# A change to a kernel

A Trainium2 kernel in raw Bass. Each change is traced through the code before it is run; then its result is given, and at the end why.

## The inputs

From the reference program:

~~~python
D_MODEL = 1024
BATCH = 1
SEQ = 512
DEPTH = 2
EPS = 1e-6
D_FF = -(-8 * D_MODEL // (3 * 256)) * 256
POOL_WINDOWS = (2, 4, 8, 16)
POOL_WIDTH = D_MODEL // 2
POOL_GROUP = POOL_WIDTH // len(POOL_WINDOWS)
HGRN_HEADS = 4
HGRN_DK = 128
HGRN_DV = (D_MODEL // 2) // HGRN_HEADS
HGRN_CHUNK = 64
HGRN_KW = HGRN_HEADS * HGRN_DK
HGRN_VW = HGRN_HEADS * HGRN_DV
HYB_IN = POOL_WIDTH + 2 * HGRN_KW + 2 * HGRN_VW
HYB_OUT = POOL_WIDTH + HGRN_VW
DIL_GROUPS = ((128, 1), (512, 4), (2048, 16))
ATT_HEADS_PER_GROUP = 8
ATT_HEAD_DIM = 64
ATT_GROUP_WIDTH = ATT_HEADS_PER_GROUP * ATT_HEAD_DIM
N_ATT_HEADS = len(DIL_GROUPS) * ATT_HEADS_PER_GROUP
ATT_QKV = 3 * len(DIL_GROUPS) * ATT_GROUP_WIDTH
ATT_OUT = ATT_GROUP_WIDTH
REL_BUCKETS = 32
REL_MAX_DIST = 2048
N_HYB = (DEPTH + 1) // 2
N_ATT = DEPTH // 2
PLE_DIM = 256
Q_BLOCK = 128
RNN_WIDTH = 512
RNN_BLOCKS = 8
CONV_WIDTH = 4
LRU_C = 8.0
DSA_HEADS = 8
DSA_HEAD_DIM = 64
IDX_HEADS = 4
IDX_DIM = 64
DSA_TOPK_MAX = 256
def setup_inputs(seed=0):
    out = dict(first_inputs(seed))
    for name, value in second_inputs(seed + 1).items():
        if name != "x":
            out[name + "_2"] = value
    return out
def setup_inputs(seed=0):
    import zlib
    import numpy as np
    out = dict(_drawn_inputs(seed))
    spreads = {}
    factors = {'hy_conv_b_2': 7.761,
     'hy_ga_b_2': 8.0,
     'hy_gx_b_2': 8.0,
     'mla_q_norm_2': 8.0,
     'mla_kv_norm_2': 8.0}
    for name, (base, spread) in spreads.items():
        noise = np.random.default_rng([zlib.crc32(name.encode()), seed]).standard_normal(out[name].shape)
        drawn = base * np.exp(spread * noise) if base else spread * noise
        out[name] = __import__('jax').numpy.asarray(drawn.astype(out[name].dtype))
    for name, factor in factors.items():
        out[name] = (out[name] * factor).astype(out[name].dtype)
    return out
~~~

## The kernel

This version passes the check below. Parts that the changes do not touch are left out, as marked.

~~~python
from contextlib import ExitStack
import numpy as np
import concourse.bass as bass
from concourse import mybir
F32 = mybir.dt.float32
F32R = mybir.dt.float32r
ACT = mybir.ActivationFunctionType
ALU = mybir.AluOpType
AX_X = mybir.AxisListType.X
P = 128
T = 512
TT = T // P
D = 1024
DC = D // P
# ... lines 15 to 19 left out
LEVELS = (64, 32, 16, 8, 4, 2, 1)
# ... lines 21 to 52 left out
def _vec_columns():
    at = 0
    for name, n in (("c", DC), ("ada_b", 96), ("norm_pre", 4 * DC), ("norm_post", 4 * DC), ("pool_scale", 4),
                    ("out_norm", 1), ("conv_w", 16), ("conv_b", 4), ("ga_b", 4), ("gx_b", 4), ("lam", 4),
                    ("ln1_g", 16), ("ln1_b", 16), ("ln2_g", 16), ("ln2_b", 16), ("q_norm", 4), ("kv_norm", 2), ("poolw", 4 * P),
# ... lines 58 to 64 left out
    at = 0
# ... lines 66 to 108 left out
class Counts:
    def __init__(self):
        self.v = {}
    def up(self, sem, by=1):
        e, o = self.v.get(id(sem), (0, 0))
        self.v[id(sem)] = (e, o + by)
        return e + (o + by)
    def at(self, sem):
        e, o = self.v.get(id(sem), (0, 0))
        return e + o
    def loop(self, eng, rounds, per):
        return Loop(self, eng, rounds, per)
class Loop:
    def __init__(self, counts, eng, rounds, per):
        self.c, self.eng, self.rounds, self.per = counts, eng, rounds, per
    def __enter__(self):
        self.start = {q: self.c.at(q) for q in self.per}
        self.cm = self.eng.Fori(0, self.rounds)
        i = self.cm.__enter__()
        for q, by in self.per.items():
            self.c.v[id(q)] = (i * by + self.start[q], 0)
        self.others = {k: v for k, v in self.c.v.items() if k not in [id(q) for q in self.per]}
        return i
    def __exit__(self, *e):
# ... lines 133 to 135 left out
        for q, by in self.per.items():
            assert self.c.v[id(q)][1] == by, (q, self.c.v[id(q)][1], by)
            self.c.v[id(q)] = (0, self.start[q] + by * self.rounds)
        assert {k: v for k, v in self.c.v.items() if k not in [id(q) for q in self.per]} == self.others
        return r
def program(nc, a, out, stop):
    with ExitStack() as ctx:
# ... lines 143 to 154 left out
        hhi = sb("hhi", [P, DC, T], F32R)
        hlo = sb("hlo", [P, DC, T], F32R)
# ... lines 157 to 163 left out
        mods = sb("mods", [P, 4, 24])
        small = sb("small", [P, 48])
        sq = sb("sq", [P, 2, T])
        tmp = sb("tmp", [P, 2, T])
        rstd = sb("rstd", [P, T])
        acc_first, acc = (q.rearrange("p (a n) -> p a n", a=2) for q in (tmp[:, 0, :], rstd[:, :]))
# ... lines 170 to 178 left out
        def vec(name, i=0, n=1):
            at, _ = VEC[name]
            return vecs[:, at + i:at + i + n]
# ... lines 182 to 187 left out
        def hin(c):
            return hhi[:, c, :], hlo[:, c, :]
        zq = sb("zq", [P, 4, T], F32, sc0)
        zg = sb("zg", [P, 4, T], F32, sc0 + 8192)
        zb = sb("zb", [P, 4, T], F32, sc1)
        zk = sb("zk", [P, 4, T], F32, sc1 + 8192)
# ... lines 194 to 196 left out
        zqe = sb("zqe", [P, 2, T], F32, h_at + 4096)
        zke = sb("zke", [P, 2, T], F32, h_at + 8192)
# ... lines 199 to 244 left out
        s.ready = ctx.enter_context(nc.semaphore("ready"))
# ... lines 246 to 254 left out
        s.h_ok = ctx.enter_context(nc.semaphore("h_ok"))
        s.y_ok = ctx.enter_context(nc.semaphore("y_ok"))
        s.sa_ok = ctx.enter_context(nc.semaphore("sa_ok"))
        s.x_ok = ctx.enter_context(nc.semaphore("x_ok"))
        s.dv = ctx.enter_context(nc.semaphore("dv"))
# ... lines 260 to 266 left out
        s.dve_to_pe = ctx.enter_context(nc.semaphore("dve_to_pe"))
# ... lines 268 to 276 left out
        s.pr_ok = ctx.enter_context(nc.semaphore("pr_ok"))
        s.tr_mm = ctx.enter_context(nc.semaphore("tr_mm"))
        s.pt_a = ctx.enter_context(nc.semaphore("pt_a"))
        s.pt_d = ctx.enter_context(nc.semaphore("pt_d"))
        s.pv_mm = ctx.enter_context(nc.semaphore("pv_mm"))
        s.o_ok = ctx.enter_context(nc.semaphore("o_ok"))
        s.ot_mm = ctx.enter_context(nc.semaphore("ot_mm"))
        s.yt_ok = ctx.enter_context(nc.semaphore("yt_ok"))
        s.sa_free = ctx.enter_context(nc.semaphore("sa_free"))
        s.p_in = ctx.enter_context(nc.semaphore("p_in"))
        s.p_ok = ctx.enter_context(nc.semaphore("p_ok"))
# ... lines 288 to 293 stand in the diff
        LB = [ctx.enter_context(nc.psum_tensor(f"lin{i}", [P, T], F32)) for i in range(4)]
        B4, B5, B6, B7 = (ctx.enter_context(nc.psum_tensor(f"bank{i}", [P, T], F32)) for i in range(4, 8))
        scratch = nc.dram_tensor("bias_rows", (3, 8, P, BIAS_PITCH), F32, kind="Internal")
        def heads_pair(hp):
            steps = []
            for j in range(TT):
                for hh in range(2):
                    rows, w = slice(64 * hh, 64 * hh + 64), P * (j + 1)
                    lo = P * max(0, j - 1)
                    seg = [(0, lo, w), (1, 0, w), (2, 0, w)]
                    at, qks, adds, vs = 0, [], [], []
# ... lines 305 to 313 left out
        def sparse_steps():
            steps = []
            for j in range(TT):
                w, moff = P * (j + 1), P * (0, 0, 2, 5)[j]
                for h in range(DSA_H):
                    rows, i = slice(64 * (h % 2), 64 * (h % 2) + 64), len(steps)
# ... lines 320 to 326 left out
        def mla_steps(g):
            steps = []
            for j in range(TT):
                for h in range(4):
                    w, tj, i = P * (j + 1), slice(j * P, (j + 1) * P), len(steps)
# ... lines 332 to 345 left out
        def _(sp):
# ... lines 347 to 373 left out
            sp.wait_ge(s.x_ok, 8 * stop)
# ... lines 375 to 377 left out
        def _(pool):
# ... lines 379 to 383 left out
            nc.gpsimd.memset(small[:, 11:12], 0.0).then_inc(s.ready, 1)
            def low(slot, size):
                pool.wait_ge(s.whi_ok, n.up(s.whi_ok))
                nc.gpsimd.tensor_tensor(wlo[:, slot, 0:size], raw[:, slot, 0:size],
                                        whi[:, slot, 0:size].bitcast(F32), ALU.subtract).then_inc(s.wlo_ok, 1)
# ... lines 389 to 397 left out
        def _(pe):
# ... lines 399 to 426 left out
            def tok_unit(slot, tile0, kc, wid, col0, cols, xs):
                for t in range(TT):
                    bank_free()
                    dst = LB[(tile0 + t) % 4]
                    for c in range(kc):
                        at = c * wid + col0
                        hi, lo = xs(c)
                        tk = slice(t * P, (t + 1) * P)
# ... lines 435 to 437 left out
            def lin(units, xs, chunks=None, after=None):
                _, kc, w = plan[st.u]
                first = None if chunks is None else (chunks, n.at(chunks))
                for j in range(units):
# ... lines 442 to 447 left out
            def lin_loop(units, xs, chunks=None, after=None):
                _, kc, w = plan[st.u]
                step = 4 * P // w
                assert units % step == 0 and step % 2 == 0
# ... lines 452 to 455 left out
                with n.loop(pe, units // step, moved) as i:
# ... lines 457 to 459 left out
                st.u += units
                st.tile += units * (w // P)
# ... lines 462 to 480 left out
            def hgrn_mixer():
                switch(s.ev_a)
                lin(6, hin, s.h_ok, lambda t: ada_sum(t, 2 * t))
                for _ in range(2):
                    pe.wait_ge(s.wlo_ok, n.up(s.wlo_ok))
                    tok_unit(st.u % 2, st.tile, DC, 256, 0, 256, hin)
                    st.u, st.tile = st.u + 1, st.tile + 4
                lin(2, hin)
                for g in range(4):
                    pe.wait_ge(s.dve_to_pe, n.up(s.dve_to_pe))
                    pe.matmul((B4, B5)[g % 2][:, :], vec("poolw", g * P, P), zw[:, g % 2, :], start=True, stop=True)\
                        .then_inc(s.pe_to_dve, 1)
                for h in range(HGRN_H):
                    for l in range(len(LEVELS) + 1):
                        pe.wait_ge(s.dve_to_pe, n.up(s.dve_to_pe))
                        q_, k_ = (zqe[:, l % 2, :], zke[:, l % 2, :]) if l < len(LEVELS) else (zq[:, h, :], zk[:, h, :])
                        for t in range(TT):
                            tk = slice(t * P, (t + 1) * P)
                            mm = pe.matmul((B4, B5)[l % 2][:, tk], k_[:, tk], q_[:, tk], start=True, stop=True)
                        mm.then_inc(s.pe_to_dve, 1)
                    pe.wait_ge(s.dve_to_pe, n.up(s.dve_to_pe))
                    for t in range(TT):
                        tk = slice(t * P, (t + 1) * P)
                        mm = pe.transpose(B7[:, tk], zke[:, 0, tk], ident)
                    mm.then_inc(s.pe_to_act, 1)
                    pe.wait_ge(s.act_to_pe, n.up(s.act_to_pe))
                    hv = slice(h * P, (h + 1) * P)
# ... lines 508 to 510 left out
                    for t in range(TT):
                        tk = slice(t * P, (t + 1) * P)
                        if t == 1:
                            pe.wait_ge(s.dve_to_pe, n.up(s.dve_to_pe))
                        mm = pe.matmul(B6[:, tk], zv[:, t, hv], za[:, t, :], start=True, stop=(t == 0))
                        if t:
                            mm = pe.matmul(B6[:, tk], zs[:, t - 1, :], zqe[:, 1, tk], start=False, stop=True)
# ... lines 518 to 577 left out
            def dilated_mixer():
                switch(s.ev_a)
                for hp in range(4):
                    lin(3, hin, s.h_ok if hp == 0 else None)
                    for cols in (256, 128):
                        pe.wait_ge(s.wlo_ok, n.up(s.wlo_ok))
                        tok_unit(st.u % 2, st.tile, DC, cols, 0, cols, hin)
# ... lines 585 to 593 left out
            def sparse_mixer():
                switch(s.ev_a)
                lin(2, hin, s.h_ok)
                pe.wait_ge(s.wlo_ok, n.up(s.wlo_ok))
                tok_unit(st.u % 2, st.tile, DC, 128, 0, 128, hin)
                st.u, st.tile = st.u + 1, st.tile + 4
                project_in()
                for j in range(1, TT):
                    for h in range(IDX_H):
                        k = (j - 1) * IDX_H + h
                        rows = slice(64 * (h % 2), 64 * (h % 2) + 64)
# ... lines 605 to 609 left out
                lin(6, hin)
                project_in()
                for t in range(4):
                    pe.wait_ge(s.dve_to_pe, n.up(s.dve_to_pe))
                    for k in range(2):
                        mm = pe.matmul((B4, B5)[k][:, :], vec("gates", (4 * k + t) * P, P), rg[:, 0, :],
# ... lines 616 to 621 left out
            def mla_mixer():
                switch(s.ev_a)
                lin(3, hin, s.h_ok)
                lin(1, hin)
# ... lines 626 to 630 left out
                hb = n.at(s.h_ok)
                for g in range(4):
                    fm_unit(st.u % 2, st.tile, 4, 3, hin, (s.h_ok, hb))
                    st.u, st.tile = st.u + 1, st.tile + 3
                    if g == 0:
                        pe.wait_ge(s.h_ok, hb + 6)
                        n.up(s.h_ok, 6)
                    fm_unit(st.u % 2, st.tile, 2, 2, lambda c: hin(4 + c), None, None, 512)
                    tok_unit(st.u % 2, st.tile + 2, 2, 512, 256, 256, lambda c: hin(4 + c))
                    st.u, st.tile = st.u + 1, st.tile + 6
                    project_in()
                    if g == 0:
                        pe.wait_ge(s.dve_to_pe, n.up(s.dve_to_pe))
                    pe.matmul(B6[:, :], con("perm"), qrr, start=True, stop=True).then_inc(s.pe_to_dve, 1)
                    pe.wait_ge(s.dve_to_pe, n.up(s.dve_to_pe))
# ... lines 646 to 648 left out
            def mlp():
                switch(s.ev_a)
                lin_loop(4, hin, s.h_ok)
                switch(s.ev_d)
                lin(2, lambda c: hidden(14 + c), s.p_ok)
                for part in range(2):
                    switch(s.ev_a)
                    lin_loop(8, hin)
# ... lines 657 to 661 left out
            def ffn(sums=None):
                switch(s.ev_d)
                lin_loop(FF_PARTS[0], hin, s.h_ok, sums and sums(0))
# ... lines 665 to 670 left out
                lin_loop(FF_PARTS[1], hin, None, sums and sums(28))
                lin(8, hidden, s.y_ok, sums_after)
            pe.wait_ge(s.ready, 1)
# ... lines 674 to 698 left out
        def _(act):
# ... lines 700 to 710 left out
            def read(units, per, func, dst, width=T, after=None):
                t0 = tile[0]
                for j in range(units):
                    for t in range(per):
                        k = j * per + t
                        act.wait_ge(s.mm, n.up(s.mm))
                        if t == per - 1:
# ... lines 718 to 720 left out
                        if after is not None:
                            after(k)
                tile[0] += units * per
            def squares(src, ready=None):
                for c in range(DC):
                    if ready is not None:
                        act.wait_ge(ready, n.up(ready))
                    if c >= 2:
                        act.wait_ge(s.ss_mm, n.up(s.ss_mm))
                    act.activation(sq[:, c % 2, :], src(c), ACT.Square).then_inc(s.sq_ok, 1)
# ... lines 731 to 739 stand in the diff
                    act.wait_ge(s.mm, n.up(s.mm))
                    if k % per == per - 1:
                        split_next()
                    if k >= 2:
                        act.wait_ge(s.ss_mm, n.up(s.ss_mm))
                    b = LB[(t0 + k) % 4]
                    act.activation(sq[:, k % 2, :], b[:, :], ACT.Square).then_inc(s.sq_ok, 1)
                    act.activation(m[:, k, :], b[:, :], ACT.Copy).then_inc(s.ev_a, 1)
                    n.up(s.ev_a)
                act.wait_ge(s.ss_mm, n.up(s.ss_mm, 2))
# ... lines 750 to 772 left out
            def silu_pair(t0, j):
                act.wait_ge(s.mm, n.up(s.mm))
                act.wait_ge(s.ev_d, n.up(s.ev_d, 2))
                act.activation(tmp[:, j, :], LB[(t0 + 2 * j) % 4][:, :], ACT.Silu).then_inc(s.sa_ok, 1)
                act.wait_ge(s.mm, n.up(s.mm))
            def hgrn_mixer():
# ... lines 779 to 781 left out
                read(2, 2, ACT.Silu, lambda k: zq[:, k, :], after=load_ada)
                read(2, 2, ACT.Silu, lambda k: zg[:, k, :], after=lambda k: load_ada(4 + k))
                read(2, 2, ACT.Copy, lambda k: zk[:, k, :])
                for h in range(HGRN_H):
# ... lines 786 to 788 left out
                    act.activation(tmp[:, h % 2, :], zk[:, h, :], ACT.Abs).then_inc(s.av, 1)
                    act.wait_ge(s.av, n.up(s.av))
                    act.activation(tmp[:, h % 2, :], tmp[:, h % 2, :], ACT.Exp, scale=-1.0).then_inc(s.av, 1)
                    act.wait_ge(s.av, n.up(s.av))
                    act.activation(tmp[:, h % 2, :], tmp[:, h % 2, :], ACT.Ln, bias=one_t).then_inc(s.act_to_dve, 1)
                act.wait_ge(s.dve_to_act, n.up(s.dve_to_act, 2))
                for h in range(HGRN_H):
                    act.activation(zk[:, h, :], zk[:, h, :], ACT.Exp).then_inc(s.act_to_dve, 1)
# ... lines 797 to 799 left out
                for h in range(HGRN_H):
                    for l in range(len(LEVELS) + 2):
# ... lines 802 to 809 left out
                    act.activation(rstd[:, :], B4[:, :], ACT.Sqrt, bias=eps_rms, scale=1.0 / P).then_inc(s.act_to_dve, 1)
# ... lines 811 to 833 left out
            def attention(steps):
# ... lines 835 to 842 left out
                for i in range(len(steps) + 3):
# ... lines 844 to 855 left out
                    if i < len(steps):
                        q = steps[i]
                        act.wait_ge(s.mx_ok, n.up(s.mx_ok))
                        act.activation(q.S[:, i % 2, 0:q.w], q.S[:, i % 2, 0:q.w], ACT.Exp,
                                       bias=mmax[:, i % 2:i % 2 + 1], accum_out=rsum[:, i % 2:i % 2 + 1])\
                            .then_inc(s.pr_ok, 1)
            def load_bias():
                act.wait_ge(s.x_ok, n.at(s.x_ok) + 1)
# ... lines 864 to 872 left out
            def dilated_mixer():
                for hp in range(4):
# ... lines 875 to 885 left out
                        act.wait_ge(s.mm, n.up(s.mm))
                        if k % 4 == 3:
                            split_next()
                        b = LB[(t0 + k) % 4]
                        if k < 4:
                            act.activation(vt[:, 0:2, k, :], b[:, 0:256].rearrange("p (g e) -> p g e", g=2), ACT.Copy)\
                                .then_inc(s.ev_a, 1)
                        else:
                            act.activation(vt[:, 2, k - 4, :], b[:, 0:P], ACT.Copy).then_inc(s.ev_a, 1)
                        n.up(s.ev_a)
                    tile[0] += 8
# ... lines 897 to 903 stand in the diff
                        split_next()
                    act.wait_ge(s.ev_d, n.up(s.ev_d) + 4)
                    if k >= 2:
                        act.wait_ge(s.ss_mm, n.up(s.ss_mm))
                    act.activation(sq[:, k % 2, :], m[:, k, :], ACT.Square).then_inc(s.sq_ok, 1)
                act.wait_ge(s.ss_mm, n.up(s.ss_mm, 2))
                tile[0] += DC
                act.activation(sq[:, 0, :], B5[:, :], ACT.Copy, scale=1.0 / D).then_inc(s.av, 1)
                act.activation(sq[:, 1, :], B5[:, :], ACT.Square, scale=1.0 / D).then_inc(s.act_to_dve, 1)
# ... lines 913 to 918 stand in the diff
                act.activation(small[:, 12:16], vec("lam", 0, 4), ACT.Abs).then_inc(s.av, 1)
                act.wait_ge(s.av, n.up(s.av))
                act.activation(small[:, 12:16], small[:, 12:16], ACT.Exp, scale=-1.0).then_inc(s.act_to_dve, 1)
                for k in range((TT - 1) * IDX_H):
                    act.wait_ge(s.pe_to_act, n.up(s.pe_to_act))
                    if k >= 2:
                        act.wait_ge(s.dve_to_act, n.up(s.dve_to_act))
                    w = P * (k // IDX_H + 2)
                    act.activation(tmp[:, k % 2, 0:w], (B4, B5)[k % 2][:, 0:w], ACT.Relu, scale=1.0 / 16)\
                        .then_inc(s.rl_ok, 1)
                act.wait_ge(s.dve_to_act, n.up(s.dve_to_act, 2))
# ... lines 930 to 932 left out
                for t in range(4):
                    act.wait_ge(s.pe_to_act, n.up(s.pe_to_act))
                    act.activation(rg[:, 1, :], B4[:, :], ACT.Sigmoid, bias=vec("ga_b", t)).then_inc(s.av, 1)
                    act.activation(rg[:, 2, :], B5[:, :], ACT.Sigmoid, bias=vec("gx_b", t)).then_inc(s.act_to_dve, 1)
                    n.up(s.av)
                    act.activation(rg[:, 6, :], yr[:, t, :], ACT.Square).then_inc(s.act_to_dve, 1)
                    act.wait_ge(s.dve_to_act, n.up(s.dve_to_act))
                    act.activation(rg[:, 3, :], rg[:, 1, :], ACT.Exp).then_inc(s.av, 1)
                    act.activation(rg[:, 4, :], rg[:, 1, :], ACT.Tanh, scale=-1.0).then_inc(s.av, 1)
                    act.wait_ge(s.av, n.up(s.av, 2))
                    act.activation(rg[:, 5, :], rg[:, 3, :], ACT.Square).then_inc(s.act_to_dve, 1)
                    act.wait_ge(s.dve_to_act, n.up(s.dve_to_act))
                    act.activation(rg[:, 6, :], rg[:, 6, :], ACT.Tanh, scale=0.7978845608028654).then_inc(s.act_to_dve, 1)
# ... lines 946 to 952 stand in the diff
                read(1, 1, ACT.Copy, lambda k: krr)
                act.wait_ge(s.ev_a, n.at(s.ev_a) + 4)
                for c in range(6):
                    if c >= 2:
                        act.wait_ge(s.ss_mm, n.up(s.ss_mm))
                    act.activation(sq[:, c % 2, :], m[:, c, :], ACT.Square).then_inc(s.sq_ok, 1)
                act.wait_ge(s.ss_mm, n.up(s.ss_mm, 2))
                act.activation(rstd[:, :], B4[:, :], ACT.Sqrt, bias=eps_rms, scale=1.0 / 512).then_inc(s.rms_ok, 1)
                act.activation(sq[:, 0, :], B5[:, :], ACT.Sqrt, bias=eps_rms, scale=1.0 / 256).then_inc(s.rms_ok, 1)
                for g in range(4):
                    t0 = tile[0]
                    for k in range(9):
# ... lines 965 to 967 left out
                        b = LB[(t0 + k) % 4]
                        if k in (0, 1, 3, 4):
                            at = 2 * k if k < 2 else 2 * k - 2
                            act.activation(qk[0:64, at, :], b[0:64, :], ACT.Copy).then_inc(s.av, 1)
                            n.up(s.av)
                            act.activation(qk[0:64, at + 1, :], b[64:P, :], ACT.Copy).then_inc(s.ev_a, 1)
                        elif k == 2:
                            act.activation(qrr, b[:, :], ACT.Copy).then_inc(s.ev_a, 1)
                        else:
                            act.activation(vm[:, k - 5, :], b[:, 0:256], ACT.Copy).then_inc(s.ev_a, 1)
# ... lines 978 to 984 stand in the diff
                for _ in range(2):
                    act.wait_ge(s.mm, n.up(s.mm, 4))
                    split_next()
                tile[0] += 8
                n.up(s.ev_d, 8)
                for part in range(2):
                    t0 = tile[0]
                    rounds = 3
                    def relu_unit(t0, j, last):
                        for t in range(2):
# ... lines 995 to 1000 left out
                            act.activation(tmp[:, t, :], LB[(t0 + 2 * j + t) % 4][:, :], ACT.Relu).then_inc(s.ev_a, 1)
                            n.up(s.ev_a)
                    with n.loop(act, rounds, {s.mm: 4, s.sa_free: 4, s.ev_a: 4, s_raw[0]: 16, s_raw[1]: 16}):
                        for j in range(2):
                            relu_unit(t0, j, False)
                    st.u += 2 * rounds
                    for j in range(2):
                        relu_unit(t0, j, True)
                    tile[0] += 16
                    if part == 0:
                        for _ in range(8):
                            act.wait_ge(s.mm, n.up(s.mm))
# ... lines 1013 to 1037 stand in the diff
            if stop > 5:
                mlp(0)
            if stop > 6:
                mla_mixer()
            if stop > 7:
                mlp(1)
        @block.vector
        def _(v):
            n = Counts()
            tile = [0]
            def chain(ins):
                ins.then_inc(s.dv, 1)
                v.wait_ge(s.dv, n.up(s.dv))
            def split_chunk(src, dst, done):
                hi, lo = dst
                chain(v.tensor_copy(hi, src))
                v.tensor_tensor(lo, src, hi.bitcast(F32), ALU.subtract).then_inc(done, 1)
                n.up(done)
            def recip():
                v.wait_ge(s.rms_ok, n.up(s.rms_ok))
                chain(v.reciprocal(rstd[:, :], rstd[:, :]))
# ... lines 1059 to 1068 stand in the diff
                    b = tmp[:, c % 2, :]
                    chain(v.tensor_tensor(b, m[:, c, :], rstd[:, :], ALU.mult))
                    v.scalar_tensor_tensor(x[:, c, :], b, mods[:, ls, 16 + c:17 + c], x[:, c, :], ALU.mult, ALU.add)\
                        .then_inc(s.x_ok, 1)
                v.wait_ge(s.x_ok, n.up(s.x_ok, 8))
            def ada_products(slot, landed, k, acc=acc):
                v.wait_ge(landed, n.up(landed, 16))
                v.wait_ge(s.ada_mm, n.up(s.ada_mm))
                b = acc[:, k % 2, :]
                chain(v.tensor_scalar(b, slot[:, 0:256], silu_c[:, 0:1], None, ALU.mult))
                for c in range(1, DC):
                    ins = v.scalar_tensor_tensor(b, slot[:, c * 256:c * 256 + 256], silu_c[:, c:c + 1], b,
                                                 ALU.mult, ALU.add)
# ... lines 1082 to 1084 left out
            def modulation(l0, nl):
                v.wait_ge(s.ada_mm, n.at(s.ada_mm) + 2)
                md = mods[:, l0:l0 + nl, :]
                chain(v.tensor_tensor(md, B5[:, 0:24 * nl].rearrange("p (l f) -> p l f", l=nl),
                                      vec("ada_b", 24 * l0, 24 * nl).rearrange("p (l f) -> p l f", l=nl), ALU.add))
                chain(v.scalar_tensor_tensor(md[:, :, 8:16], md[:, :, 8:16], 1.0,
                                             vec("norm_pre", 8 * l0, 8 * nl).rearrange("p (l f) -> p l f", l=nl),
                                             ALU.add, ALU.mult))
                chain(v.tensor_tensor(md[:, :, 16:24], md[:, :, 16:24],
                                      vec("norm_post", 8 * l0, 8 * nl).rearrange("p (l f) -> p l f", l=nl), ALU.mult))
# ... lines 1095 to 1098 left out
            def halves(ap, m_):
                return ap.rearrange("p (b two j) -> p b two j", two=2, j=m_)
            def hgrn_mixer():
# ... lines 1102 to 1105 left out
                for h in range(HGRN_H):
                    v.wait_ge(s.act_to_dve, n.up(s.act_to_dve))
                    b = tmp[:, h % 2, :]
                    chain(v.scalar_tensor_tensor(b, zk[:, h, :], 0.0, b, ALU.min, ALU.subtract))
                    chain(v.tensor_tensor_scan(zb[:, h, :], con("reset"), b, 0.0, ALU.mult, ALU.add))
                    v.tensor_tensor(zk[:, h, :], b, zk[:, h, :], ALU.subtract).then_inc(s.dve_to_act, 1)
                v.wait_ge(s.act_to_dve, n.up(s.act_to_dve, 4))
                v.wait_ge(s.ev_a, n.at(s.ev_a) + 4)
                for g, win in enumerate(POOL_WINDOWS):
                    src, k, w = zu[:, g, :], 1, 0
                    bufs = (tmp[:, 0, :], tmp[:, 1, :])
                    while k < win:
                        dst = bufs[w % 2]
                        v.tensor_copy(dst[:, 0:k], src[:, 0:k]).then_inc(s.dv, 1)
                        n.up(s.dv)
                        chain(v.tensor_tensor(dst[:, k:T], src[:, k:T], src[:, 0:T - k], ALU.add))
                        src, k, w = dst, 2 * k, w + 1
                    if g >= 2:
                        v.wait_ge(s.pe_to_dve, n.up(s.pe_to_dve))
                        chain(v.tensor_scalar(zt[:, :, :].rearrange("p t k -> p (t k)"), (B4, B5)[g % 2][:, :],
                                              vec("pool_scale", g - 2), None, ALU.mult))
                        split_chunk(zt[:, :, :].rearrange("p t k -> p (t k)"), hidden(g - 2), s.y_ok)
                    d = zw[:, g % 2, :]
                    v.tensor_tensor(d[:, 0:16], src[:, 0:16], con("inv", 16 * g, 16), ALU.mult).then_inc(s.dv, 1)
                    n.up(s.dv)
                    chain(v.tensor_scalar(d[:, 16:T], src[:, 16:T], 1.0 / win, None, ALU.mult))
                    v.tensor_tensor(d, d, zu[:, g, :], ALU.subtract).then_inc(s.dve_to_pe, 1)
                    n.up(s.dve_to_pe)
                for g in range(2, 4):
                    v.wait_ge(s.pe_to_dve, n.up(s.pe_to_dve))
                    v.wait_ge(s.y_ok, n.at(s.y_ok))
                    chain(v.tensor_scalar(zt[:, :, :].rearrange("p t k -> p (t k)"), (B4, B5)[g % 2][:, :],
                                          vec("pool_scale", g), None, ALU.mult))
                    split_chunk(zt[:, :, :].rearrange("p t k -> p (t k)"), hidden(g), s.y_ok)
                for h in range(HGRN_H):
                    v.wait_ge(s.y_ok, n.at(s.y_ok))
                    b = zb[:, h, :]
                    L = len(LEVELS)
                    def exponents(l):
                        e = ze[:, l % 2, :]
                        v.wait_ge(s.dve_to_pe, n.at(s.dve_to_pe))
                        if l < L:
                            k = LEVELS[l]
                            bb, ee = halves(b, k), halves(e, k)
                            r = bb[:, :, 0, k - 1:k].broadcast_to([P, T // (2 * k), k])
                            v.tensor_tensor(ee[:, :, 1, :], bb[:, :, 1, :], r, ALU.subtract).then_inc(s.dv, 1)
                            n.up(s.dv)
                            v.tensor_tensor(ee[:, :, 0, :], r, bb[:, :, 0, :], ALU.subtract).then_inc(s.dve_to_act, 1)
                        elif l == L:
                            v.tensor_copy(e, b).then_inc(s.dve_to_act, 1)
                        else:
                            bt, et = (y.rearrange("p (t j) -> p t j", t=TT) for y in (b, e))
                            end = bt[:, :, P - 1:P].broadcast_to([P, TT, P])
                            v.tensor_tensor(et, end, bt, ALU.subtract).then_inc(s.dve_to_act, 1)
                    def collect(l, done=s.dv):
                        v.wait_ge(s.pe_to_dve, n.up(s.pe_to_dve))
                        ps = (B4, B5)[l % 2][:, :].rearrange("p (t j) -> p t j", t=TT)
                        mask = (con("level", l * P, P) if l < L else ident).unsqueeze(1).broadcast_to([P, TT, P])
                        if l == 0:
                            chain(v.tensor_tensor(za[:, :, :], ps, mask, ALU.mult))
                        else:
                            chain(v.tensor_tensor(zt[:, :, :], ps, mask, ALU.mult))
                            v.tensor_tensor(za[:, :, :], za[:, :, :], zt[:, :, :], ALU.add).then_inc(done, 1)
                            v.wait_ge(done, n.up(done))
                    exponents(0)
                    for l in range(L):
# ... lines 1172 to 1180 stand in the diff
                    collect(L - 1)
                    exponents(L + 1)
                    v.wait_ge(s.act_to_dve, n.up(s.act_to_dve))
                    e = ze[:, L % 2, :]
                    collect(L)
                    chain(v.tensor_tensor(zqe[:, 1, :], zq[:, h, :], e, ALU.mult))
                    chain(v.tensor_copy(decay, e.rearrange("p (t j) -> p t j", t=TT)[:, :, P - 1:P]))
                    v.wait_ge(s.act_to_dve, n.up(s.act_to_dve))
                    v.tensor_tensor(zke[:, 0, :], zk[:, h, :], ze[:, (L + 1) % 2, :], ALU.mult).then_inc(s.dve_to_pe, 1)
                    v.wait_ge(s.dve_to_pe, n.up(s.dve_to_pe))
                    v.wait_ge(s.pe_to_dve, n.up(s.pe_to_dve))
                    chain(v.tensor_copy(zs[:, 0, :], B7[:, 0:P]))
                    chain(v.scalar_tensor_tensor(zs[:, 1, :], zs[:, 0, :], decay[:, 1:2], B7[:, P:2 * P],
                                                 ALU.mult, ALU.add))
                    v.scalar_tensor_tensor(zs[:, 2, :], zs[:, 1, :], decay[:, 2:3], B7[:, 2 * P:3 * P],
                                           ALU.mult, ALU.add).then_inc(s.dve_to_pe, 1)
                    n.up(s.dve_to_pe)
                    v.wait_ge(s.act_to_dve, n.up(s.act_to_dve))
                    chain(v.reciprocal(rstd[:, :], rstd[:, :]))
                    chain(v.tensor_tensor(tmp[:, 0, :], B6[:, :], rstd[:, :], ALU.mult))
                    chain(v.scalar_tensor_tensor(tmp[:, 0, :], tmp[:, 0, :], vec("out_norm"), zg[:, h, :],
                                                 ALU.mult, ALU.mult))
                    split_chunk(tmp[:, 0, :], hidden(4 + h), s.y_ok)
                n.up(s.dve_to_act, HGRN_H * (1 + len(LEVELS) + 2))
                skip(8)
            def swiglu_in(size, ada=False):
                t0 = tile[0]
                moved = {s.mm: 4, s.sa_ok: 2, s.dv: 2, s.ev_d: 4}
                if ada:
                    moved.update({s.dv: 2 + 2 * (DC - 1), s.ada_mm: 2, ada_in[0]: 16, ada_in[1]: 16})
                with n.loop(v, size // 2, moved) as i:
                    for j in range(2):
# ... lines 1213 to 1216 left out
                        v.tensor_tensor(sq[:, j, :], tmp[:, j, :], LB[(t0 + 2 * j + 1) % 4][:, :], ALU.mult)\
# ... lines 1218 to 1221 left out
                        v.tensor_tensor(lo, sq[:, j, :], hi.bitcast(F32), ALU.subtract).then_inc(s.y_ok, 1)
                tile[0] += 2 * size
            def ffn(ls, ada=False):
                pre_norm(ls)
# ... lines 1226 to 1233 left out
                for k in range(DC):
                    v.wait_ge(s.mm, n.up(s.mm))
                    v.tensor_tensor(m[:, k, :], m[:, k, :], LB[(tile[0] + k) % 4][:, :], ALU.add)\
# ... lines 1237 to 1239 left out
                post_norm(ls)
# ... lines 1241 to 1246 left out
            def attention(steps):
                group = []
                for i in range(len(steps) + 3):
                    if i < len(steps):
                        q = steps[i]
                        if q.slope is not None:
                            v.scalar_tensor_tensor(bh[:, 0:q.w], q.slope[1], q.slope[0], q.slope[2],
                                                   ALU.mult, ALU.add).then_inc(s.dv, 1)
                            v.wait_ge(s.dv, n.up(s.dv))
                        v.wait_ge(s.sc_mm, n.up(s.sc_mm))
                        for k, (bank, at, w, add, _) in enumerate(q.adds):
                            done = s.sc_rd if k == len(q.adds) - 1 else s.dv
                            src = bank[:, at:at + w] if len(q.adds) < 3 else bank[:, 0:w]
                            if add is None:
                                v.tensor_scalar(q.S[:, i % 2, at:at + w], src, q.scale, None, ALU.mult)\
                                    .then_inc(done, 1)
                            else:
                                v.scalar_tensor_tensor(q.S[:, i % 2, at:at + w], src, q.scale, add,
                                                       ALU.mult, ALU.add).then_inc(done, 1)
# ... lines 1266 to 1270 left out
                    if 2 <= i < len(steps) + 2 and steps[i - 2].last:
# ... lines 1272 to 1274 left out
                        v.wait_ge(s.dv, n.at(s.dv))
# ... lines 1276 to 1280 left out
                    if 1 <= i <= len(steps):
# ... lines 1282 to 1284 left out
                        v.reciprocal(rinv8[:, q.col // 64:q.col // 64 + 1], rsum[:, (i - 1) % 2:(i - 1) % 2 + 1])\
                            .then_inc(s.dv, 1)
                        n.up(s.dv)
# ... lines 1288 to 1295 left out
                    if i >= 3 and steps[i - 3].last:
                        q = steps[i - 3]
                        v.wait_ge(s.yt_ok, n.up(s.yt_ok))
                        if q.j == TT - 1:
                            for k in range(q.nout):
                                split_chunk(q.Y[:, k, :], hidden(q.chunk + k), s.y_ok)
                v.wait_ge(s.y_ok, n.at(s.y_ok))
            def dilated_mixer(ls):
                pre_norm(ls)
# ... lines 1305 to 1309 left out
                post_norm(ls)
            def add_tiles(fresh):
                for k in range(DC):
                    v.wait_ge(s.mm, n.up(s.mm))
                    b = LB[(tile[0] + k) % 4]
                    if fresh:
                        v.scalar_tensor_tensor(m[:, k, :], x[:, k, :], ALPHA, b[:, :], ALU.mult, ALU.add)\
                            .then_inc(s.ev_d, 1)
                    else:
                        chain(v.tensor_tensor(m[:, k, :], m[:, k, :], b[:, :], ALU.add))
                        v.scalar_tensor_tensor(m[:, k, :], x[:, k, :], ALPHA, m[:, k, :], ALU.mult, ALU.add)\
                            .then_inc(s.ev_d, 1)
                    n.up(s.ev_d)
                tile[0] += DC
            def layer_norm(g, b, i, again):
                v.wait_ge(s.act_to_dve, n.up(s.act_to_dve))
                v.scalar_tensor_tensor(rstd[:, :], B4[:, :], 1.0 / D, sq[:, 1, :], ALU.mult, ALU.subtract)\
                    .then_inc(s.dve_to_act, 1)
# ... lines 1328 to 1340 stand in the diff
                chain(v.tensor_scalar(q, e, 2.0, None, ALU.add))
                chain(v.reciprocal(q, q))
                chain(v.tensor_tensor(e, e, q, ALU.mult))
                chain(v.tensor_tensor(q, e, e, ALU.mult))
                chain(v.tensor_scalar(w, q, 1.0 / 15, 1.0 / 13, ALU.mult, ALU.add))
                for k in (11, 9, 7, 5, 3, 1):
                    chain(v.tensor_tensor(w, w, q, ALU.mult))
                    chain(v.tensor_scalar(w, w, 1.0 / k, None, ALU.add))
                chain(v.tensor_tensor(e, e, w, ALU.mult))
                chain(v.tensor_scalar(q, vec("lam", 0, 4), -1.0, 0.0, ALU.mult, ALU.max))
                chain(v.scalar_tensor_tensor(e, e, 2.0, q, ALU.mult, ALU.add))
                chain(v.tensor_scalar(e, e, -8.0, None, ALU.mult))
            def sparse_mixer():
                for c in range(DC):
                    split_chunk(x[:, c, :], hin(c), s.h_ok)
                skip(20)
                log_decay_scale()
                for j in range(1, TT):
                    w, off = P * (j + 1), P * (0, 0, 2, 5)[j]
                    isc = msk[:, off:off + w]
                    for h in range(IDX_H):
                        k = (j - 1) * IDX_H + h
                        v.wait_ge(s.rl_ok, n.up(s.rl_ok))
                        b, wt = tmp[:, k % 2, 0:w], vi[:, j, 64 + h:65 + h]
                        if h == 0:
                            v.tensor_scalar(isc, b, wt, None, ALU.mult).then_inc(s.dve_to_act, 1)
                        else:
                            v.scalar_tensor_tensor(isc, b, wt, isc, ALU.mult, ALU.add).then_inc(s.dve_to_act, 1)
                        n.up(s.dve_to_act)
                        v.wait_ge(s.dve_to_act, n.at(s.dve_to_act))
                for j in range(1, TT):
                    w, off = P * (j + 1), P * (0, 0, 2, 5)[j]
                    isc, diag = msk[:, off:off + w], msk[:, off + w - P:off + w]
                    chain(v.tensor_tensor(diag, diag, con("causal"), ALU.add))
# ... lines 1375 to 1379 left out
                for t in range(4):
                    xc, r_, ig, a_, th, w_, gt, hs = (rg[:, k, :] for k in range(8))
                    cw = lambda k: vec("conv_w", 4 * k + t)
                    chain(v.tensor_scalar(xc, xr[:, t, :], cw(3), vec("conv_b", t), ALU.mult, ALU.add))
                    for k in range(3):
                        d = 3 - k
                        ins = v.scalar_tensor_tensor(xc[:, d:T], xr[:, t, 0:T - d], cw(k), xc[:, d:T],
                                                     ALU.mult, ALU.add)
                        if k < 2:
                            chain(ins)
                    ins.then_inc(s.dve_to_pe, 1)
                    v.wait_ge(s.dve_to_pe, n.up(s.dve_to_pe))
# ... lines 1392 to 1396 left out
                    chain(v.tensor_scalar(gt, gt, 0.044715, 1.0, ALU.mult, ALU.add))
# ... lines 1398 to 1400 left out
                    v.scalar_tensor_tensor(w_, w_, 1.0, th, ALU.add, ALU.mult).then_inc(s.dve_to_act, 1)
                    n.up(s.dve_to_act)
                    v.wait_ge(s.act_to_dve, n.up(s.act_to_dve))
                    chain(v.scalar_tensor_tensor(gt, gt, 1.0, yr[:, t, :], ALU.add, ALU.mult))
                    v.wait_ge(s.act_to_dve, n.up(s.act_to_dve))
                    chain(v.tensor_tensor(w_, w_, ig, ALU.mult))
                    chain(v.tensor_tensor_scan(hs, a_, w_, 0.0, ALU.mult, ALU.add))
                    chain(v.scalar_tensor_tensor(hs, gt, 0.5, hs, ALU.mult, ALU.mult))
                    split_chunk(hs, hidden(t), s.y_ok)
# ... lines 1410 to 1414 left out
                layer_norm("ln1_g", "ln1_b", 0, stop > 5)
            def rotate(first, src):
                v.wait_ge(s.pe_to_dve, n.up(s.pe_to_dve))
                chain(v.tensor_tensor(tmp[:, 0, :], B6[:, :], con("sin"), ALU.mult))
                chain(v.tensor_tensor(tmp[:, 1, :], src, con("cos"), ALU.mult))
                for h in range(4):
                    r = slice(32 * h, 32 * h + 32)
                    ins = v.tensor_tensor(qk[64:96, first + h, :], tmp[r, 0, :], tmp[r, 1, :], ALU.add)
                    if h < 3:
                        chain(ins)
                ins.then_inc(s.dve_to_pe, 1)
                v.wait_ge(s.dve_to_pe, n.up(s.dve_to_pe))
            def mla_mixer():
                skip(7)
                for c in range(6):
                    if c in (0, 4):
                        root = rstd[:, :] if c == 0 else sq[:, 0, :]
                        v.wait_ge(s.rms_ok, n.up(s.rms_ok))
                        chain(v.reciprocal(root, root))
                    gain = vec("q_norm", c) if c < 4 else vec("kv_norm", c - 4)
                    chain(v.scalar_tensor_tensor(tmp[:, c % 2, :], m[:, c, :], gain, root, ALU.mult, ALU.mult))
                    split_chunk(tmp[:, c % 2, :], hin(c), s.h_ok)
                v.wait_ge(s.h_ok, n.at(s.h_ok))
# ... lines 1438 to 1443 left out
                layer_norm("ln1_g", "ln1_b", 1, stop > 7)
            def mlp(i):
                v.wait_ge(s.p_in, n.up(s.p_in, 16))
                for c in range(2):
                    split_chunk(pin[:, c, :], hidden(14 + c), s.p_ok)
# ... lines 1449 to 1456 left out
                for part in range(2):
                    t0 = tile[0]
                    with n.loop(v, 4, {s.mm: 4, s.ev_a: 4, s.dv: 4, s.sa_free: 4}) as r:
                        for t in range(4):
                            n.up(s.mm)
                            v.wait_ge(s.ev_a, n.up(s.ev_a) + 4)
                            v.tensor_tensor(sq[:, t % 2, :], tmp[:, t % 2, :], tmp[:, t % 2, :], ALU.mult)\
# ... lines 1464 to 1467 left out
                            v.tensor_tensor(lo, sq[:, t % 2, :], hi.bitcast(F32), ALU.subtract).then_inc(s.y_ok, 1)
                    n.up(s.y_ok, 16)
                    tile[0] += 16
                    if part == 0:
                        for k in range(8):
                            v.wait_ge(s.mm, n.up(s.mm))
                            v.tensor_tensor(m[:, k, :], m[:, k, :], LB[(tile[0] + k) % 4][:, :], ALU.add)\
# ... lines 1475 to 1478 left out
                layer_norm("ln2_g", "ln2_b", i, i == 0 and stop > 6)
# ... lines 1480 to 1489 left out
            pre_norm(0)
# ... lines 1491 to 1538 left out
        at = lambda kind, g: span(kind * 1536 + g * 512 + hp * P, P)
# ... lines 1540 to 1581 left out
def constants():
    p, f = np.arange(P)[:, None], np.arange(P)[None, :]
    level = []
    for k in LEVELS:
# ... lines 1586 to 1613 left out
def kernel(**inputs):
# ... lines 1615 to 1617 left out
    arrays = {
        "x": np.ascontiguousarray(v["x"][0].T.reshape(DC, P, T).transpose(1, 0, 2)),
        "w": weight_stream(v),
        "ada": np.concatenate([block_of(v["ada_w"][l, k], [P * c for c in range(DC)], slice(j, j + 256))
# ... lines 1622 to 1636 left out
~~~

## The check

Each version is built for the chip and then run in the instruction-level simulator with its race detector on. The run must end, and the outputs must be finite and agree with the reference within bounds. A version can fail by a data race, a semaphore race, a deadlock, NaN or inf, wrong values, a read of memory that it has not written, or a refusal by the build. The simulator fills memory that was never written with NaN and refuses most reads of bytes that still belong to an earlier tile.

## Change 1, to the kernel above

~~~diff
--- before.py
+++ after.py
@@ -288,6 +288,8 @@
         s.rl_ok = ctx.enter_context(nc.semaphore("rl_ok"))
         s.top_ok = ctx.enter_context(nc.semaphore("top_ok"))
         s.ada_acc = ctx.enter_context(nc.semaphore("ada_acc"))
+        s.nb_ok = ctx.enter_context(nc.semaphore("nb_ok"))
+        s.hi_ok = ctx.enter_context(nc.semaphore("hi_ok"))
         ada_b_in = [ctx.enter_context(nc.semaphore(f"ada_b_in{i}")) for i in range(4)]
         ada_in = [ctx.enter_context(nc.semaphore(f"ada_in{i}")) for i in range(6)]
         s_raw = (s.raw0, s.raw1)
@@ -731,9 +733,13 @@
                 act.wait_ge(s.ss_mm, n.up(s.ss_mm, 2))
             def root(scale, eps):
                 act.activation(rstd[:, :], B4[:, :], ACT.Sqrt, bias=eps, scale=scale).then_inc(s.rms_ok, 1)
-            def pre_norm(ready=s.x_ok):
+            def pre_norm(ls, ready=s.x_ok):
                 squares(lambda c: x[:, c, :], ready)
                 root(1.0 / D, eps_rms)
+                for c in range(DC):
+                    act.wait_ge(s.nb_ok, n.up(s.nb_ok))
+                    act.activation(hhi[:, c, :], tmp[:, c % 2, :], ACT.Identity, bias=mods[:, ls, c:c + 1])\
+                        .then_inc(s.hi_ok, 1)
             def out_tiles(units, per, src=None):
                 t0 = tile[0]
                 for k in range(DC):
@@ -897,7 +903,7 @@
                     attention(heads_pair(hp))
                 out_tiles(2, 4)
                 root(1.0 / D, eps_rms)
-            def z_squares(units, per):
+            def z_squares(per, bias, again):
                 for k in range(DC):
                     act.wait_ge(s.mm, n.up(s.mm))
                     if k % per == per - 1:
@@ -913,6 +919,11 @@
                 n.up(s.av)
                 act.wait_ge(s.dve_to_act, n.up(s.dve_to_act))
                 act.activation(rstd[:, :], rstd[:, :], ACT.Sqrt, bias=eps_ln).then_inc(s.rms_ok, 1)
+                for c in range(DC):
+                    act.wait_ge(s.nb_ok, n.up(s.nb_ok))
+                    if again:
+                        act.activation(hhi[:, c, :], tmp[:, c % 2, :], ACT.Identity, bias=bias(c)).then_inc(s.hi_ok, 1)
+                    act.activation(x[:, c, :], tmp[:, c % 2, :], ACT.Identity, bias=bias(c)).then_inc(s.x_ok, 1)
             def sparse_mixer():
                 read(2, 2, ACT.Copy, lambda k: qk[:, k, :])
                 read(1, 4, ACT.Copy, lambda k: vi[:, k, :], P)
@@ -946,7 +957,7 @@
                     act.wait_ge(s.dve_to_act, n.up(s.dve_to_act))
                     act.activation(rg[:, 5, :], rg[:, 5, :], ACT.Sqrt).then_inc(s.act_to_dve, 1)
                 attention(sparse_steps())
-                z_squares(4, 2)
+                z_squares(2, lambda c: vec("ln1_b", c), stop > 5)
             def mla_mixer():
                 t0 = tile[0]
                 read(3, 2, ACT.Copy, lambda k: m[:, k, :])
@@ -978,7 +989,7 @@
                         n.up(s.ev_a)
                     tile[0] += 9
                     attention(mla_steps(g))
-                z_squares(4, 2)
+                z_squares(2, lambda c: vec("ln1_b", 8 + c), stop > 7)
             def mlp(i):
                 act.dma_start(pin[:, :, :], a["p"][i]).then_inc(s.p_in, 16)
                 read(4, 2, ACT.Sigmoid, lambda k: m[:, k, :])
@@ -1013,25 +1024,25 @@
                             split_next()
                         tile[0] += 8
                         n.up(s.ev_d, 8)
-                z_squares(8, 1)
+                z_squares(1, lambda c: vec("ln2_b", 8 * i + c), i == 0 and stop > 6)
             act.wait_ge(s.vecs_in, 16)
             act.wait_ge(s.ready, 1)
             act.activation(silu_c, vec("c", 0, 8), ACT.Silu).then_inc(s.silu_ok, 1)
             for u in range(2):
                 split(u, plan[u][1] * plan[u][2])
             act.wait_ge(s.x_in, 16)
-            pre_norm(None)
+            pre_norm(0, None)
             hgrn_mixer()
             if stop > 1:
-                pre_norm()
+                pre_norm(1)
                 ffn(True)
             if stop > 2:
                 load_bias()
-                pre_norm()
+                pre_norm(2)
                 write_bias()
                 dilated_mixer()
             if stop > 3:
-                pre_norm()
+                pre_norm(3)
                 ffn()
             if stop > 4:
                 sparse_mixer()
@@ -1059,10 +1070,18 @@
             def pre_norm(ls):
                 recip()
                 for c in range(DC):
-                    b = tmp[:, c % 2, :]
-                    chain(v.tensor_tensor(b, x[:, c, :], rstd[:, :], ALU.mult))
-                    chain(v.tensor_scalar(b, b, mods[:, ls, 8 + c:9 + c], mods[:, ls, c:c + 1], ALU.mult, ALU.add))
-                    split_chunk(b, hin(c), s.h_ok)
+                    if c >= 2:
+                        v.wait_ge(s.h_ok, n.at(s.h_ok))
+                    v.scalar_tensor_tensor(tmp[:, c % 2, :], x[:, c, :], mods[:, ls, 8 + c:9 + c], rstd[:, :],
+                                           ALU.mult, ALU.mult).then_inc(s.nb_ok, 1)
+                    if c:
+                        low_part(c - 1, mods[:, ls, c - 1:c])
+                low_part(DC - 1, mods[:, ls, DC - 1:DC])
+            def low_part(c, shift):
+                v.wait_ge(s.hi_ok, n.up(s.hi_ok))
+                v.scalar_tensor_tensor(hlo[:, c, :], tmp[:, c % 2, :], shift, hhi[:, c, :].bitcast(F32),
+                                       ALU.add, ALU.subtract).then_inc(s.h_ok, 1)
+                n.up(s.h_ok)
             def post_norm(ls):
                 recip()
                 for c in range(DC):
@@ -1172,9 +1191,12 @@
                         exponents(l + 1)
                         v.wait_ge(s.act_to_dve, n.up(s.act_to_dve))
                         e = ze[:, l % 2, :]
-                        v.tensor_tensor(zqe[:, l % 2, :], zq[:, h, :], e, ALU.mult).then_inc(s.dv, 1)
+                        eh, qh, kh, qd, kd = (halves(y, LEVELS[l]) for y in (
+                            e, zq[:, h, :], zk[:, h, :], zqe[:, l % 2, :], zke[:, l % 2, :]))
+                        v.tensor_tensor(qd[:, :, 1, :], qh[:, :, 1, :], eh[:, :, 1, :], ALU.mult).then_inc(s.dv, 1)
                         n.up(s.dv)
-                        v.tensor_tensor(zke[:, l % 2, :], zk[:, h, :], e, ALU.mult).then_inc(s.dve_to_pe, 1)
+                        v.tensor_tensor(kd[:, :, 0, :], kh[:, :, 0, :], eh[:, :, 0, :], ALU.mult)\
+                            .then_inc(s.dve_to_pe, 1)
                         n.up(s.dve_to_pe)
                         if l:
                             collect(l - 1, s.dve_to_pe if l == L - 1 else s.dv)
@@ -1328,13 +1350,16 @@
                 recip()
                 for c in range(DC):
                     y = tmp[:, c % 2, :]
+                    if c >= 2:
+                        v.wait_ge(s.x_ok, n.up(s.x_ok))
+                        v.wait_ge(s.h_ok, n.at(s.h_ok))
                     chain(v.tensor_tensor(y, m[:, c, :], sq[:, 0, :], ALU.subtract))
-                    chain(v.tensor_tensor(y, y, rstd[:, :], ALU.mult))
-                    v.tensor_scalar(x[:, c, :], y, vec(g, 8 * i + c), vec(b, 8 * i + c), ALU.mult, ALU.add)\
-                        .then_inc(s.x_ok, 1)
-                    v.wait_ge(s.x_ok, n.up(s.x_ok))
-                    if again:
-                        split_chunk(x[:, c, :], hin(c), s.h_ok)
+                    v.scalar_tensor_tensor(y, y, vec(g, 8 * i + c), rstd[:, :], ALU.mult, ALU.mult).then_inc(s.nb_ok, 1)
+                    if again and c:
+                        low_part(c - 1, vec(b, 8 * i + c - 1))
+                if again:
+                    low_part(DC - 1, vec(b, 8 * i + DC - 1))
+                v.wait_ge(s.x_ok, n.up(s.x_ok, 2))
             def log_decay_scale():
                 e, q, w = small[:, 12:16], small[:, 28:32], small[:, 36:40]
                 v.wait_ge(s.act_to_dve, n.up(s.act_to_dve))
~~~

### Trace

1. The hunks, in order.
- Two new semaphores, `nb_ok` and `hi_ok`.
- ScalarE `pre_norm(ls)`: eight Identity activations, `tmp[:, c % 2, :]` plus `mods[:, ls, c]` into `hhi[:, c, :]`; waits `nb_ok`, raises `hi_ok`.
- `z_squares(per, bias, again)`: per chunk waits `nb_ok`, writes `hhi` if `again` (`hi_ok`), writes `x[:, c, :]` (`x_ok`).
- Call sites pass the bias columns, `again` and `ls`.
- VectorE `pre_norm`: one op into `tmp` raising `nb_ok`; new `low_part` writes `hlo`, raises `h_ok`.
- HGRN levels: only half 1 of `zqe` and half 0 of `zke` are written.
- VectorE `layer_norm`: new waits on `x_ok` and `h_ok`; the bias add and the `x` write move to ScalarE.

2. Counts in `pre_norm(0)`. VectorE c=0 raises `nb_ok` to 1. c=1 raises it to 2, then `low_part(0)` waits `hi_ok >= 1` and raises `h_ok` to 1. c=2 waits `h_ok >= 1`, writes slot 0, `nb_ok` 3, then `low_part(1)`. c=7 waits `h_ok >= 6`, then `low_part(6)` and `low_part(7)` bring `h_ok` to 8. ScalarE chunk c waits `nb_ok >= c + 1`, which needs only `hi_ok >= c - 1`, already raised by ScalarE itself. No cycle forms, and `h_ok` still rises by 8, the number TensorE consumes.

3. Is slot `tmp[:, c % 2, :]` overwritten too early? At chunk c, `n.at(s.h_ok)` is c-1, covering `low_part(c - 2)`, the last VectorE reader of the slot. That op waited `hi_ok >= c - 1`, so ScalarE's read is complete too. `low_part(c)` reads `tmp` written by its own engine; the order runs through `nb_ok`, ScalarE, `hi_ok`. The bias `mods[:, ls, c:c + 1]` is written by chained ops in `modulation`, and the ScalarE read follows `nb_ok`, raised later on VectorE; the calls of `modulation` are left out. Values: `b = x*scale*rstd`, `hi = b + shift` stored as F32R, `lo = (b + shift) - hi`. This matches the former split up to rounding.

4. Counts in `layer_norm`. ScalarE raises `x_ok` 8 times. VectorE counts six (c=2..7) plus `n.up(s.x_ok, 2)`, which is 8. At c=2 the wait `x_ok >= base + 1` covers ScalarE's read of slot 0 for `x[:, 0, :]`, and `h_ok` covers `low_part(0)`. With `again` false, `h_ok` is unchanged and that wait is already met. `x_ok` totals 8 per sublayer, agreeing with `sp.wait_ge(s.x_ok, 8 * stop)`. `hi_ok` rises only under `again`, and the conditions agree on both engines (`stop > 5`, `stop > 7`, `i == 0 and stop > 6`). Bias columns `c`, `8 + c`, `8 * i + c` equal `vec(b, 8 * i + c)`. VectorE's reads of `x` in `add_tiles` precede `nb_ok`, so ScalarE's write of `x` comes after them. ScalarE does not count its own `x_ok` increments; its `x_ok` waits stand in `pre_norm` and `load_bias`, called before the first `z_squares`. The counts hold.

5. Operand legality. ScalarE writes an F32R SBUF tensor with a `[128,1]` pointer bias. On F32R as an activation output the Trainium skill does not say. `low_part` has two SBUF tensor inputs and a pointer scalar, all from partition 0. A refusal cannot be shown from the printed lines, so this stays a small open risk.

6. The HGRN hunk: who reads `zqe` and `zke`? TensorE:
`pe.matmul((B4, B5)[l % 2][:, tk], k_[:, tk], q_[:, tk], start=True, stop=True)` with `q_, k_ = zqe[:, l % 2, :], zke[:, l % 2, :]` and `tk` a full 128 columns. For h=0, l=0, `LEVELS[0] = 64`: VectorE now writes `zqe[:, 0, 64:128]` and `zke[:, 0, 0:64]` of each 128-token block. The matmul also reads `zqe[:, 0, 0:64]` and `zke[:, 0, 64:128]`, which this version has not written under those names. For l=1 (k=32, slot 1) columns 0:32 and 64:96 of `zqe` are unwritten likewise. At l=6 (k=1, slot 0) the odd columns of `zqe` are written, and column 0 is untouched by every level.

7. What lies in those bytes? `zqe = sb("zqe", [P, 2, T], F32, h_at + 4096)` spans bytes 4096 to 8192 past `h_at`, and `zke` spans 8192 to 12288. These are placed at explicit offsets, so they overlay another tensor. The definition of `h_at` is left out. `hhi` and `hlo` hold 8 × 512 × 4 = 16384 bytes each, and the name and sizes fit an overlay on `hhi` chunks 2-3 and 4-5. In either case the unwritten halves are not `zqe` or `zke` data at h=0, l=0: they hold an earlier tensor's values or were never written. The passing code wrote both slots whole (`v.tensor_tensor(zqe[:, l % 2, :], zq[:, h, :], e, ALU.mult)`) before each read, and the diff adds no fill.

8. Does the mask absorb the stale values? The matmul contracts over partitions, so entry (key s, query t) uses only column s of `zke` and column t of `zqe`. `collect` multiplies by `con("level", l * P, P)`; its construction is left out, but `exponents` gives decaying exponents for a query in half 1 against a key in half 0, which are the halves still written. If stale bytes are finite, products times a zero mask vanish and `za` is right. If they are the NaN fill, `ps * mask` is NaN and spreads into `za`. Arithmetic therefore rescues only the finite case, and it does not alter who owns the bytes: the simulator refuses most reads of bytes that still belong to an earlier tile, and the matmul's read comes before any mask.

9. Ordering around the two narrowed ops. Both keep their increments (`s.dv`, `s.dve_to_pe`) and no wait was removed. TensorE still waits `dve_to_pe` before each level. `zqe[:, 1, :]` and `zke[:, 0, :]` are still written whole after `collect(L)`, so from head 1 on those two slots are fully owned; `zqe[:, 0, :]` and `zke[:, 1, :]` keep unwritten columns through all heads. Shapes `[P, T/(2k), k]` agree across all five views, down to `[128, 256, 1]` at k=1.

10. Weighing. Steps 2 to 4 close for counts, slots and values. Step 5 leaves a possible build refusal, which would come first but is not supported by any printed rule. Steps 6 to 8 give a read that occurs on every schedule: the first level matmul of head 0 reads `zqe[:, 0, 0:64]` and `zke[:, 0, 64:128]`, never written under those names. Should the overlay be treated as plain bytes with finite `hhi` values, the mask would hide it and the version would pass. The forecast is a refused read of memory that still holds another tensor's data.

Verdict before the run: it reads memory that it has not written, or goes out of bounds (chance of passing: 30 in 100).

### Result

The version read memory that it had not written, or went out of bounds.

~~~text
RuntimeError: Attempt to read data for sbuf tensor zke_73 (id: 30) accessed memory that's potentially conflicting with
  - hhi_53 (line 149, 
~~~

## Trying a fix

Steps 6 and 7 found this: the message, cut after `line 149`, names `zke_73` (id 30) as the tensor read and `hhi_53` as the possible conflict. Before TensorE first reads each slot, a repair must supply the halves that the narrowed ops omit.

~~~diff
--- before.py
+++ after.py
@@ -1194,4 +1194,7 @@
                         eh, qh, kh, qd, kd = (halves(y, LEVELS[l]) for y in (
                             e, zq[:, h, :], zk[:, h, :], zqe[:, l % 2, :], zke[:, l % 2, :]))
+                        if h == 0 and l < 2:
+                            chain(v.tensor_tensor(qd[:, :, 0, :], qh[:, :, 0, :], eh[:, :, 0, :], ALU.mult))
+                            chain(v.tensor_tensor(kd[:, :, 1, :], kh[:, :, 1, :], eh[:, :, 1, :], ALU.mult))
                         v.tensor_tensor(qd[:, :, 1, :], qh[:, :, 1, :], eh[:, :, 1, :], ALU.mult).then_inc(s.dv, 1)
                         n.up(s.dv)
~~~

Levels 0 and 1 of head 0 now cover both slots of `zqe` and `zke` before `dve_to_pe` lets TensorE read. Later narrowed levels find finite values there, which the level mask should multiply by zero; its construction is left out. `chain` counts its own `dv` increments, so no count shifts. The F32R activation output, or a race in the reworked norms that the early stop hid, remains the main risk. Chance of passing: 80 in 100.

The patched version passed the check.

The run confirms that filling both slots at head 0, levels 0 and 1, closes the refused read, and that no race in the reworked norms was hidden; the patched version was not run on a chip. It cures the fault. It gives up the narrowing at those two levels of head 0 and adds two `chain` waits at each, more order than disjoint halves need. Filling both tensors just before the head loop would likely serve too; no run tried it.

## Why change 1 failed

The rule comes from the stated check: bytes stay with the earlier tensor until they are written under the new name. Before the change, whole-slot writes such as `v.tensor_tensor(zke[:, l % 2, :], zk[:, h, :], e, ALU.mult)` took over all of a slot ahead of TensorE's first read of it. The message does not name the reading instruction; the level matmul is the likely reader, and `zqe` has the same gap.

Later levels still read leftover halves, now `zqe` and `zke` products, and rely on the level mask; the passing run shows that the values agree in the simulator. With finite `hhi` leftovers a zero mask would likely cancel them on a chip as well (not run); the mask's construction is left out, so that is not settled.

The trace in hindsight. Step 6 decided it: half-written slots against a 128-column matmul read; steps 7 and 8 supplied the overlay and the ownership rule. Step 9 holds: `zqe[:, 1, :]` and `zke[:, 0, :]` are written whole after `collect(L)`, while in each 128-token block column 0 of `zqe[:, 0, :]` and column 127 of `zke[:, 1, :]`, among others, are written by no level of the failing version. Step 7 guessed the overlay from the left-out `h_at`; the message confirms `hhi`. Only the finite case of step 8 rested on the unprinted mask. The pass of the patched version settles step 5: the build accepted the F32R activation output.

To carry over. When a change narrows a write into a tensor, whether it lies over another or in memory never written, compare the columns written with the columns each reader takes on the first use of every slot; a mask applied after the read does not make the read legal.
